# A change to a kernel

A Trainium2 kernel in Tile. Each change is traced through the code before it is run; then its result is given, and at the end why.

## The inputs

From the reference program:

~~~python
D_MODEL = 1024
BATCH = 1
SEQ = 1024
DEPTH = 1
CHUNK = 64
Q_BLOCK = 128
NORM_EPS = 1e-6
MLA_HEADS = 8
MLA_Q_RANK = 384
MLA_KV_RANK = 256
MLA_NOPE = 64
MLA_ROPE = 32
MLA_QK_DIM = MLA_NOPE + MLA_ROPE
MLA_V = 64
ROPE_THETA = 10000.0
FOX_HEADS = 8
FOX_HEAD_DIM = 64
FOX_WIDTH = FOX_HEADS * FOX_HEAD_DIM
SSM_HEADS = 16
SSM_HEAD_DIM = 64
SSM_INNER = SSM_HEADS * SSM_HEAD_DIM
SSM_GROUPS = 2
SSM_STATE = 128
SSM_CONV = 4
SSM_XBC = SSM_INNER + 2 * SSM_GROUPS * SSM_STATE
D_FF = 2816
FFN_CONV = 3
N_BRANCH = 3
MLA_OUT = MLA_HEADS * MLA_V
MLA_IN = MLA_Q_RANK + MLA_KV_RANK + MLA_ROPE
FOX_IN = 3 * FOX_WIDTH + FOX_HEADS
SSM_IN = SSM_INNER + SSM_XBC + SSM_HEADS
GATE_IN = N_BRANCH * D_MODEL
D_IN = MLA_IN + FOX_IN + SSM_IN + GATE_IN
kernel_name = "hybrid_mla_fox_ssd_gated_block"
~~~

The reference program's inputs, by name, type and shape:

~~~text
x: float32 [1, 1024, 1024]
positions: int32 [1, 1024]
norm_mix_g: float32 [1, 1024]
w_in: float32 [1, 1024, 7864]
b_gate: float32 [1, 3072]
mla_q_norm_g: float32 [1, 384]
mla_w_uq: float32 [1, 384, 768]
mla_kv_norm_g: float32 [1, 256]
mla_w_ukv: float32 [1, 256, 1024]
mla_q_gain: float32 [1, 96]
mla_k_gain: float32 [1, 96]
fox_q_gain: float32 [1, 64]
fox_k_gain: float32 [1, 64]
fox_b_f: float32 [1, 8]
ssm_conv_w: float32 [1, 4, 1536]
ssm_conv_b: float32 [1, 1536]
ssm_dt_bias: float32 [1, 16]
ssm_A_log: float32 [1, 16]
ssm_D: float32 [1, 16]
ssm_norm_g: float32 [1, 1024]
w_br_mla: float32 [1, 512, 1024]
w_br_fox: float32 [1, 512, 1024]
w_br_ssm: float32 [1, 1024, 1024]
w_out: float32 [1, 1024, 1024]
norm_ffn_g: float32 [1, 1024]
ffn_w_up: float32 [1, 1024, 5632]
ffn_conv_w: float32 [1, 3, 5632]
ffn_conv_b: float32 [1, 5632]
ffn_w_down: float32 [1, 2816, 1024]
~~~

## The kernel

This version passes the check below. Parts that the changes do not touch are left out, as marked.

~~~python
import math
from contextlib import ExitStack
import numpy as np
import concourse.bass as bass
import concourse.tile as tile
from concourse import mybir
from concourse.masks import make_identity
from concourse._compat import with_exitstack
F32 = mybir.dt.float32
F32R = mybir.dt.float32r
BF16 = mybir.dt.bfloat16
I32 = mybir.dt.int32
# ... lines 13 to 15 left out
PSUM = bass.MemoryType.PSUM
DRAM = bass.MemoryType.DRAM
P = 128
D = 1024
S = 1024
NT = S // P
NK = D // P
# ... lines 23 to 29 left out
NFH = NFF // 2
def f32(ap):
    return ap.bitcast(F32)
@with_exitstack
def block_kernel(ctx: ExitStack, tc: tile.TileContext, x, positions, norm_mix_g, w_in, b_gate,
# ... lines 35 to 39 left out
    V, A, G, T, SY = nc.vector, nc.scalar, nc.gpsimd, nc.tensor, nc.sync
    def TP(name, bufs, **kw):
        if kw.get("space") != DRAM:
            kw["reuse_waits"] = "tile"
        return tc.tile_pool(name=name, bufs=bufs, **kw)
# ... lines 45 to 53 left out
    def scratch(shape, name, dt=F32):
        return dp.tile(shape, dt, name=name, tag=name)
# ... lines 56 to 62 left out
    g_d = [scratch([NK, P, S], f"g_d{b}") for b in range(3)]
    att_d = [scratch([512, S], f"att_d{b}") for b in range(2)]
    cum_d = scratch([2, P, P], "cum_d")
    ys_d = scratch([NK, P, S], "ys_d")
# ... lines 67 to 80 left out
    G.affine_select(out=tri, in_=ones, compare_op=ALU.is_ge, fill=0.0, base=0,
                    pattern=[[1, P]], channel_multiplier=-1)
    strict = const([P, P], F32, "strict")
    G.affine_select(out=strict, in_=ones, compare_op=ALU.is_gt, fill=0.0, base=0,
                    pattern=[[-1, P]], channel_multiplier=1)
    mssd = const([P, 4, P], BF16, "mssd")
    G.memset(mssd, 0.0)
    G.affine_select(out=mssd, in_=mssd, compare_op=ALU.is_ge, fill=NEG, base=0,
                    pattern=[[0, 4], [1, P]], channel_multiplier=-1)
    mfox = const([P, P], BF16, "mfox")
    G.memset(mfox, 0.0)
    G.affine_select(out=mfox, in_=mfox, compare_op=ALU.is_ge, fill=NEG, base=0,
                    pattern=[[-1, P]], channel_multiplier=1)
# ... lines 94 to 96 left out
    def bcast(src, n, name, pool=None):
# ... lines 98 to 103 left out
    pc_n = const([P, NK], F32, "pc_n")
# ... lines 105 to 109 left out
    def uid(s):
        cnt[0] += 1
        return f"{s}_{cnt[0]}"
    def split(h, l, src, he=None, le=None):
        he = he or A
        le = le or V
        i = A.activation(h, src, AF.Copy) if he is A else he.tensor_copy(h, src)
        return i, le.tensor_sub(l, src, f32(h))
    def rsqrt(pool, y, v, n):
        yi = pool.tile([P, n], I32, name=uid("rs_i"), tag="rs_i")
        V.tensor_single_scalar(yi, v.bitcast(I32), 1, op=ALU.logical_shift_right)
# ... lines 121 to 123 left out
        for _ in range(3):
# ... lines 125 to 131 left out
    def mm3(ps, lh, ll, rh, rl, nk):
        n = 3 * nk
        i = 0
        for k in range(nk):
            for a, b in ((lh, rh), (lh, rl), (ll, rh)):
                T.matmul(ps, a(k), b(k), start=(i == 0), stop=(i == n - 1))
                i += 1
# ... lines 139 to 142 left out
    def norm_tile(pool, tag, spool, psp, xt, gbc, h, l, t, ptag):
# ... lines 144 to 149 left out
        A.activation(xn, xt, AF.Square, accum_out=ss)
# ... lines 151 to 158 left out
        half, c0 = t // 4, (t % 4) * P
        for g in range(2):
            pt = psp.tile([P, 4, P], F32, name=uid("pt"), tag=ptag, bufs=2)
# ... lines 162 to 164 left out
            hs = h[half][:, 4 * g:4 * g + 4, c0:c0 + P]
# ... lines 166 to 169 left out
    def tok(hl, t):
        half, c0 = t // 4, (t % 4) * P
# ... lines 172 to 175 left out
    psp = pjp.enter_context(TP("psb", 1, space=PSUM))
    def acc(name="acc", tag="mm"):
        return psp.tile([P, 512], F32, name=uid(name), tag=tag, bufs=4 if tag == "mm" else 2)
    def tps(shape=None):
        return psp.tile(shape or [P, 4, P], F32, name=uid("tp"), tag="tp", bufs=2)
# ... lines 181 to 234 left out
        V.scalar_tensor_tensor(out=ra, in0=rc, scalar=-1.0, in1=rc, op0=ALU.mult, op1=ALU.max)
# ... lines 236 to 238 left out
        A.activation(cos, ra, AF.Sin, bias=hpi, scale=-1.0)
# ... lines 240 to 244 left out
        pt = psp.tile([P, 84], F32, name="pcp", tag="tp", bufs=2)
        T.transpose(pt, pr, ident[0:84, 0:84])
        A.activation(pc_g, pt, AF.Copy, scale=0.5)
# ... lines 248 to 257 left out
        pt = psp.tile([P, NK], F32, name="pcn", tag="tp", bufs=2)
        T.transpose(pt, pr, ident[0:NK, 0:NK])
        A.activation(pc_n, pt, AF.Copy)
        for col, src, sc in ((gq_col, mla_q_gain, 96.0 ** -0.5), (gk_col, mla_k_gain, 1.0)):
# ... lines 262 to 265 left out
        for col, src, sc in ((fq_col, fox_q_gain, 0.125), (fk_col, fox_k_gain, 1.0)):
# ... lines 267 to 292 left out
                raw = mp.tile([P, 1, 512], F32, name=uid("raw"), tag="raw", bufs=3)[:, 0, :]
# ... lines 294 to 303 left out
        def load_cols(k0, k1, c0=0, c1=672):
# ... lines 305 to 307 left out
                raw = mp.tile([P, 1, 672], F32, name=uid("raw"), tag="sq", bufs=1)
            else:
                raw = mp.tile([P, 1, 512], F32, name=uid("raw"), tag="raw", bufs=3)[:, :, 0:c1 - c0]
# ... lines 311 to 383 left out
            raw = fvp.tile([P, 2, 256], F32, name=uid("raw"), tag="vr", bufs=2)
# ... lines 385 to 397 left out
                raw = zrp.tile([P, 2, 512], F32, name=uid("raw"), tag="zr", bufs=4)
            else:
                raw = f32(fpl.tile([P, 2, 512], F32R, name=uid("raw"), tag=("wh", "wl")[k // 2 % 2]))
            SY.dma_start(raw, w_inv[:, k:k + 2, c0:c0 + 512])
            raws.append((k, raw))
    def heads_turn(t, qn, kn):
        for src, col, dsts in ((qn, gq_col, (q_h, q_l)), (kn, gk_col, (k_h, k_l))):
            for g in range(2):
# ... lines 406 to 409 left out
                sl = mp.tile([96, 4, P], F32R, name=uid("sl"), tag="sl")
# ... lines 411 to 415 left out
    with ExitStack() as pm:
# ... lines 417 to 431 left out
        for t in range(NT):
# ... lines 433 to 443 left out
            for i in range(2):
# ... lines 445 to 449 left out
                hs = slice(4 * i, 4 * i + 4)
# ... lines 451 to 492 left out
        k, raw = raws.pop(0)
# ... lines 494 to 499 left out
    for _ in range(NK // 2):
# ... lines 501 to 503 left out
    fpl = pfl.enter_context(TP("fill", 2, side="right"))
# ... lines 505 to 513 left out
    def ft(n, shape=(P, NT, 24), d=F32):
        return fp.tile(list(shape), d, name=n, tag=n)
# ... lines 516 to 520 left out
        V.scalar_tensor_tensor(out=yn, in0=yv, scalar=-1.0, in1=yv, op0=ALU.mult, op1=ALU.min)
# ... lines 522 to 531 left out
        V.scalar_tensor_tensor(out=q_, in0=q_, scalar=1.0, in1=s_, op0=ALU.add, op1=ALU.mult)
        V.tensor_scalar_max(mn[:, :, 8:24], yv[:, :, 8:24], 0.0)
        V.scalar_tensor_tensor(out=dt, in0=q_[:, :, 8:24], scalar=2.0, in1=mn[:, :, 8:24],
                               op0=ALU.mult, op1=ALU.add)
        V.tensor_scalar_min(mn[:, :, 0:8], yv[:, :, 0:8], 0.0)
        V.scalar_tensor_tensor(out=lf, in0=q_[:, :, 0:8], scalar=-2.0, in1=mn[:, :, 0:8],
                               op0=ALU.mult, op1=ALU.add)
# ... lines 539 to 543 left out
        V.scalar_tensor_tensor(out=dtA, in0=dt, scalar=-1.0,
                               in1=Ab.unsqueeze(1).to_broadcast([P, NT, 16]), op0=ALU.mult, op1=ALU.mult)
# ... lines 546 to 555 left out
        Fh, Fl = (fpl.tile([8, S], F32R, name=n, tag="t4", bufs=4) for n in ("Fh", "Fl"))
# ... lines 557 to 586 left out
        pt = tps([P, P])
# ... lines 588 to 591 left out
    with px:
# ... lines 593 to 605 left out
        waiting = []
        def turned(which, t, qn):
# ... lines 608 to 612 left out
            sl = xp.tile([P, 4, P], F32R, name=uid("fsl"), tag="fsl", bufs=2)
# ... lines 614 to 620 left out
        with tc.manual_schedule(engines={mybir.EngineType.PE, mybir.EngineType.DVE, mybir.EngineType.Activation}):
            for i, which in enumerate((3, 0, 1, 4)):
                wh, wl = w5[i]
                for t in range(NT):
# ... lines 625 to 635 left out
                    if waiting and waiting[0][0] <= units - 2:
                        turned(*waiting.pop(0)[1:])
# ... lines 638 to 644 left out
                    else:
# ... lines 646 to 656 left out
                        waiting.append((units, which, t, qn))
    pf.close()
    pjp.close()
    def load_w(pool, src, nk=NK, he=None, le=None):
        raw = pool.tile([P, nk, P], F32, name=uid("wr"), tag="wr")
        SY.dma_start(raw, src)
        h = pool.tile([P, nk, P], F32R, name=uid("wh"), tag="wh")
        l = pool.tile([P, nk, P], F32R, name=uid("wl"), tag="wl")
        split(h, l, raw, he, le)
        return h, l
# ... lines 667 to 682 left out
        if h is not None and any(e is h for e in queue):
            run_until(h[0])
    class Ring:
# ... lines 686 to 688 left out
        def get(self):
            pool, shape, dt, tag, bufs = self.a
# ... lines 691 to 697 left out
    def fill_load(c0):
        raw, rl = f_wr.get()
        SY.dma_start(raw, w_inv[:, :, c0:c0 + P])
        h, _ = f_wh.get()
        l, _ = f_wl.get()
        later(4.0, lambda: A.activation(h, raw, AF.Copy))
        rl[0] = later(5.3, lambda: V.tensor_sub(l, raw, f32(h)))
        return h, l, rl
    def conv_done(j, u, ul, t0):
        a, al = f_t4.get()
# ... lines 708 to 727 left out
        al[0] = step(1.0, out(512, S))
        ul[0] = step(0.0, lambda: SY.dma_start(xbc_d[j], u))
    def all_fill():
        conv = [("c", j, C_XBC + j * P) for j in range(12)]
        gates = [(b, j, C_G + b * D + j * P) for b in (1, 0, 2) for j in range(NK)]
        blocks = list(gates)
        for n in range(12):
            blocks.insert(20 * n // 11, conv[n])
        nxt = fill_load(blocks[0][2])
        for n, (kind, j, c0) in enumerate(blocks):
            wh, wl, rl = nxt
            if n + 1 < len(blocks):
                nxt = fill_load(blocks[n + 1][2])
            force(rl[0])
            u, ul = f_t4.get()
            for half in range(2):
                ps, pl = f_ps.get()
                hs = slice(512 * half, 512 * half + 512)
# ... lines 746 to 751 left out
                if kind == "c":
                    fn = lambda ps=ps, hs=hs, u=u: A.activation(u[:, hs], ps, AF.Copy)
                else:
                    fn = lambda ps=ps, hs=hs, u=u, r=8 * kind + j: A.activation(
                        u[:, hs], ps, AF.Tanh, bias=pc_g[:, r:r + 1], scale=0.5)
                pl[0] = later(1.4, fn)
                if half == 1:
                    if kind == "c":
                        conv_done(j, u, ul, 2.2)
                    else:
                        ul[0] = later(2.0, lambda u=u, g=g_d[kind][j]: SY.dma_start(g, u))
                yield 1.3
    fill = all_fill()
    owed = [0.0]
    def advance(gen):
        c = next(gen, None)
        if c is not None:
# ... lines 769 to 771 left out
    def merge(streams, fill_us):
        st = [[e[0], max(e[1], 0.01), 0.0, e[2] if len(e) > 2 else 0.0] for e in streams]
        owed[0] += fill_us
        if owed[0] > 0.65:
            st.append([fill, owed[0], 0.0, 0.0])
        while st:
            s_ = min(st, key=lambda e: e[3] + (1.0 - e[3]) * e[2] / e[1])
            if s_[0] is fill and s_[2] >= s_[1] - 0.65:
# ... lines 780 to 783 left out
            if c is None:
# ... lines 785 to 787 left out
    class Head:
        pass
    def load_head(pool, br, h):
        o = Head()
        o.br, o.h = br, h
        t = [pool.tile([P, S], F32R, name=uid(n), tag=n) for n in ("qk0", "qk1", "qk2", "qk3")]
# ... lines 794 to 800 left out
        for i, r, src in parts:
            n = src.shape[1]
            SY.dma_start(f32(t[i][r:r + n, :]), src[h])
# ... lines 804 to 813 left out
    def score_row(o, i, pn):
# ... lines 815 to 817 left out
        p_, _ = a_pm.get()
        nmx, _ = a_nmx.get()
        rs, rl = a_rs.get()
        pss = []
        qs = slice(i * P, i * P + P)
        for ci, (a, b) in enumerate(chunks):
            ps, pl = a_s.get()
            w = max(b - a, 256)
            last = ci == len(chunks) - 1
            for i_, (q_, k_) in enumerate(o.passes):
                T.matmul(ps[:, :w], q_[:, qs], k_[:, a:a + w], start=i_ == 0,
                         stop=not last and i_ == len(o.passes) - 1)
            if last:
                T.matmul(ps[:, b - a - P:b - a], identb, mask, start=False, stop=True)
            c = len(o.passes) * w / 2400
            later(c + 0.1, lambda ps=ps, ci=ci, a=a, b=b: V.reduce_max(
                nmx[:, ci:ci + 1], ps[:, :b - a], axis=AX, negate=True))
            pss.append((ps, pl))
            if not last:
# ... lines 837 to 844 left out
        def norm():
# ... lines 846 to 848 left out
            G.tensor_scalar(p_[:, 0:n * P], p_[:, 0:n * P], rs[:, 3:4], 0.0, op0=ALU.mult, op1=ALU.add)
        rl[0] = later(c + 2.6, norm)
        pn.append((p_, rl))
# ... lines 852 to 855 left out
    def values(o, jp, pn):
        po = o_acc[:, jp % 2, :]
        def pv(kp, th, tl):
            full = kp < jp
            k0, k1 = 2 * kp, 2 * kp + 1
            T.matmul(po, o.vv[:, k0, :], th[:, 0:256], start=kp == 0, stop=False)
# ... lines 862 to 868 left out
            T.matmul(po, o.vv[:, k0, :], tl[:, 0:256], start=False, stop=not full)
        def done():
            o1, l1 = a_o1.get()
            o2, l2 = a_o2.get()
            later(0.3, lambda: A.activation(o1, po[64:128, :], AF.Copy))
            o_last[jp % 2] = later(0.31, lambda: A.activation(o2, po[0:64, :], AF.Copy))
            def fin():
                V.tensor_add(o2, o2, o1)
                SY.dma_start(att_d[o.br][o.h * 64:o.h * 64 + 64, jp * 256:jp * 256 + 256], o2)
            l1[0] = l2[0] = later(2.2, fin)
        for _, rl in pn:
            force(rl[0])
        for kp in range(jp + 1):
# ... lines 882 to 887 left out
            th, _ = a_th.get()
            tl, _ = a_tl.get()
            c = 0.11 * off / P
            later(c + 0.05, lambda th=th, pt=pt, off=off: A.activation(th[:, :off], pt[:, :off], AF.Copy))
            pl[0] = later(c + 0.6, lambda th=th, tl=tl, pt=pt, off=off: V.tensor_sub(
                tl[:, :off], pt[:, :off], f32(th[:, :off])))
            pend.append((pv, kp, th, tl, pl, jp, done if kp == jp else None))
# ... lines 895 to 901 left out
    def run_pv():
        pv, kp, th, tl, pl, jp, done = pend.pop(0)
# ... lines 904 to 907 left out
        if done is not None:
# ... lines 909 to 915 left out
    with ExitStack() as pt__:
        atp = pt__.enter_context(TP("atp", 2))
        psp = pt__.enter_context(TP("psa", 1, space=PSUM))
        atp_lead = atp.tile([P, 64], F32, name="lead4", tag="lead4", bufs=1)
        a_pm = Ring(atp, [P, S], F32, "pm", 6)
# ... lines 921 to 924 left out
        a_s = Ring(psp, [P, 512], F32, "s", 3)
        a_tp = Ring(psp, [P, 512], F32, "tp", 2)
        o_acc = psp.tile([P, 2, 256], F32, name="o", tag="o")
        with tc.manual_schedule(engines={mybir.EngineType.PE, mybir.EngineType.DVE}):
# ... lines 929 to 931 left out
            heads = {0: load_head(atp, *names[0])}
            load_values(atp, heads[0])
            done = []
            for n in range(len(units) + 2):
                st, share = [], 0.0
                if n < len(units):
                    hn_, jp = units[n]
                    if jp == 0 and hn_ + 1 < 16:
                        heads[hn_ + 1] = load_head(atp, *names[hn_ + 1])
                    if jp == 3 and hn_ + 1 < 16:
                        load_values(atp, heads[hn_ + 1])
                    pn = []
                    done.append((heads[hn_], jp, pn))
                    share += cost_s(jp)
                    st.append((scores(heads[hn_], jp, pn), cost_s(jp, len(heads[hn_].passes))))
                if n >= 2:
                    share += cost_v(done[n - 2][1])
                    st.append((values(*done[n - 2]), cost_v(done[n - 2][1])))
# ... lines 950 to 955 left out
    with ExitStack() as ps__:
        pool = ps__.enter_context(TP("ssp", 2))
        psp = ps__.enter_context(TP("pss", 1, space=PSUM))
        Db = bcast(ssm_D[0], 16, "Db", pool)
        ind, _ = f_t4.get()
# ... lines 961 to 980 left out
        def load_xs(o, c):
            o.xs, _ = f_t4.get()
            o.xs = o.xs.rearrange("p (j s) -> p j s", j=8)
            SY.dma_start(o.xs, xbc_d[0:8, :, c * P:c * P + P].rearrange("j p s -> p j s"))
        def hb(t, c, hs=slice(0, 16)):
            return t[:, c, hs].unsqueeze(2).to_broadcast([P, hs.stop - hs.start, 64])
        def ssd_a(o, c):
# ... lines 988 to 991 left out
            for g in range(2):
                pt = psp.tile([P, 512], F32, name=uid("stp"), tag="ts", bufs=2)
                for j in range(4):
                    T.transpose(pt[:, j * P:j * P + P], o.xs[:, 4 * g + j, :], ident)
                A.activation(xT[:, 512 * g:512 * g + 512], pt, AF.Copy)
# ... lines 997 to 1003 left out
            split(o.xdt[:, :, 0:64], o.xdt[:, :, 64:128], xd)
# ... lines 1005 to 1010 left out
            for g in range(2):
                hs = slice(8 * g, 8 * g + 8)
                pcb = psp.tile([P, 512], F32, name=uid("pcb"), tag="seg", bufs=2)
# ... lines 1014 to 1017 left out
                A.activation(o.bT[:, g, :], pcb[:, P:2 * P], AF.Copy)
                yield 0.33
                for q in range(2):
                    pse = psp.tile([P, 512], F32, name=uid("pse"), tag="seg", bufs=2)
# ... lines 1022 to 1030 left out
                    split(Eh, El, E)
                    o.E.append((Eh, El))
                    yield 0.43
        def ssd_b(o, c, prev):
            zt, _ = f_t4.get()
            SY.dma_start(zt, z_d[c * P:c * P + P, :])
            for g in range(2):
                hs = slice(8 * g, 8 * g + 8)
                for q in range(2):
                    py = psp.tile([P, 4, P], F32, name=uid("py"), tag="py", bufs=2)
# ... lines 1041 to 1044 left out
                    h4 = slice(8 * g + 4 * q, 8 * g + 4 * q + 4)
# ... lines 1046 to 1048 left out
                if prev is not None:
                    po = psp.tile([P, 512], F32, name=uid("pof"), tag="ts", bufs=2)
                    T.matmul(po, o.bc[:, 2 + g, :], prev.hst[:, hs, :], start=True, stop=True)
                    tmp = pool.tile([P, 8, 64], F32, name=uid("yo"), tag="yo", bufs=1)
                    V.tensor_mul(tmp, po.rearrange("p (h d) -> p h d", d=64), hb(ea, c, hs))
                    V.tensor_add(o.y[:, hs, :], o.y[:, hs, :], tmp)
                    yield 0.86
            if c + 1 < NT:
                o.hst = pool.tile([P, 16, 64], F32, name=uid("hst"), tag="hst")
                for g in range(2):
                    hs = slice(8 * g, 8 * g + 8)
                    ps_ = psp.tile([P, 512], F32, name=uid("pst"), tag="ts", bufs=2)
                    T.matmul(ps_, o.bT[:, g, :], o.xdd[:, hs, :], start=True, stop=True)
                    psv = ps_.rearrange("p (h d) -> p h d", d=64)
                    if prev is None:
                        V.tensor_copy(o.hst[:, hs, :], psv)
                    else:
                        V.tensor_mul(o.hst[:, hs, :], prev.hst[:, hs, :], hb(cdec, c, hs))
                        V.tensor_add(o.hst[:, hs, :], o.hst[:, hs, :], psv)
                    yield 0.86
            yf = o.y.rearrange("p h d -> p (h d)")
            V.scalar_tensor_tensor(out=yf, in0=yf, scalar=0.5, in1=zt, op0=ALU.mult, op1=ALU.mult)
            o.yT = pool.tile([P, 8, P], F32, name=uid("yT"), tag="yT", bufs=1)
            ss = pool.tile([P, 1], F32, name=uid("yss"), tag="yss")
            A.activation(o.yT.rearrange("p j s -> p (j s)"), yf, AF.Square, accum_out=ss)
            v = pool.tile([P, 1], F32, name=uid("yv1"), tag="yv1")
            V.tensor_scalar(v, ss, 1.0 / D, EPS, op0=ALU.mult, op1=ALU.add)
            r = pool.tile([P, 1], F32, name=uid("yr1"), tag="yr1")
            rsqrt(pool, r, v, 1)
            A.activation(yf, yf, AF.Copy, scale=r)
        def ssd_c(o, c):
            yf = o.y.rearrange("p h d -> p (h d)")
            for g in range(2):
# ... lines 1082 to 1088 stand in the diff
            obj = {c: Head() for c in range(NT)}
            load_bc(obj[0], 0)
            seg_rows(0)
            for q in range(4):
                seg_cols(0, q)
            load_xs(obj[0], 0)
            merge([], 10.0)
            for c in range(NT + 2):
                st = []
                if c < NT:
                    st.append((ssd_a(obj[c], c), 3.26))
                if 0 <= c - 2 < NT:
                    st.append((ssd_c(obj[c - 2], c - 2), 0.88, 0.6 if c <= NT else 0.9))
                if 0 <= c - 1 < NT:
                    st.append((ssd_b(obj[c - 1], c - 1, obj.get(c - 2)), 6.6, 0.25 if c < NT else 0.1))
                merge(st, FILL_SSD[c])
            for _ in range(4):
# ... lines 1106 to 1157 stand in the diff
    def whl():
        turn[0] += 1
        pool, bufs = (fp3, 1) if turn[0] % 3 == 0 else (fpl, 2)
        return (pool.tile([P, NK, P], F32R, name=uid(n), tag=n, bufs=bufs) for n in ("wh", "wl"))
    pt3 = ExitStack()
    t3p = pt3.enter_context(TP("t3p", 1, side="right"))
    T3f = t3p.tile([P, 4, 512], F32, name="T3f", tag="T3f")
    psp = ctx.enter_context(TP("psf", 1, space=PSUM))
    h2h, h2l = mh, ml
    def norm2(t, xt):
        xn = fpl.tile([P, D], F32, name=uid("xn"), tag="t4", bufs=4)
        ss = t3p.tile([P, 1], F32, name=uid("nss"), tag="nss", bufs=2)
        A.activation(xn, xt, AF.Square, accum_out=ss)
        v = t3p.tile([P, 1], F32, name=uid("nv"), tag="nv", bufs=2)
        V.tensor_scalar(v, ss, 1.0 / D, EPS, op0=ALU.mult, op1=ALU.add)
        r = t3p.tile([P, 1], F32, name=uid("nr"), tag="nr", bufs=2)
        rsqrt(t3p, r, v, 1)
        V.scalar_tensor_tensor(out=xn, in0=xt, scalar=r, in1=gff, op0=ALU.mult, op1=ALU.mult)
        half, c0 = t // 4, (t % 4) * P
        cs = slice(c0, c0 + P)
        pts = []
        for g in range(2):
            pt = psp.tile([P, 4, P], F32, name=uid("pt"), tag="mm", bufs=2)
# ... lines 1181 to 1183 left out
            pts.append(pt)
            if half == 0 or g == 1:
                hs = h2h[half][:, 4 * g:4 * g + 4, cs]
                A.activation(hs, pt, AF.Copy)
                V.tensor_sub(h2l[half][:, 4 * g:4 * g + 4, cs], pt, f32(hs))
        if half == 1:
            b12 = xrp.tile([P, 4, P], F32, name=uid("b12"), tag="b12", bufs=1)
            A.activation(b12, pts[0], AF.Copy)
# ... lines 1192 to 1195 left out
            hs = h2h[1][:, 0:4, cs]
            A.activation(hs, b12, AF.Copy)
            V.tensor_sub(h2l[1][:, 0:4, cs], b12, f32(hs))
    upv = ffn_w_up[0].rearrange("(k p) c -> p k c", p=P)
    def raws(i):
        out_ = []
        if i % 2 and i > 1:
            two = t3p.tile([P, 2, NK, P], F32, name=uid("wr2"), tag="T3f")
        for n, j in enumerate((i, i + NFF)):
            if i % 2 and i > 1:
                raw = two[:, n]
            else:
                raw = fpl.tile([P, NK, P], F32, name=uid("wr"), tag="wr", bufs=2)
            SY.dma_start(raw, upv[:, :, j * P:j * P + P])
            out_.append(raw)
        return out_
    def halves(raw, n=NK):
        if n == 4:
            h, l = (upb.tile([P, n, P], F32R, name=uid(t), tag=t) for t in ("h22", "l22"))
        else:
# ... lines 1216 to 1228 stand in the diff
    FIRST = 4
    order2 = tc.manual_schedule(engines={mybir.EngineType.PE})
    order2.__enter__()
    po_ = ExitStack()
    ops = [po_.enter_context(TP(f"op{i}", 1)) for i in range(5)]
    wov = w_out[0].rearrange("(k p) c -> p k c", p=P)
    oh, ol = [], []
    for nh in range(2):
        hl = []
        for kk in range(2):
            h, l = (ops[4 if nh else 2 * kk + i].tile([P, 4, 512], F32R, name=uid(n), tag=f"{n}{nh}{kk}")
                    for i, n in enumerate(("woh", "wol")))
            hl.append((h, l))
            for k in range(0, 4, 2):
                late = nh == 0 and kk == 1
                raw = fpl.tile([P, 2, 512], F32, name=uid("raw"), tag="t4" if late else "wr", bufs=4 if late else 2)
                SY.dma_start(raw, wov[:, 4 * kk + k:4 * kk + k + 2, 512 * nh:512 * nh + 512])
                if nh == 0:
                    for i in range(2):
                        e = split(h[:, k + i, :], l[:, k + i, :], raw[:, i, :])
                    if kk == 0 and k == 2:
                        pass
                else:
                    split(h[:, k:k + 2, :], l[:, k:k + 2, :], raw)
        oh.append([hl[k // 4][0][:, k % 4, :] for k in range(NK)])
        ol.append([hl[k // 4][1][:, k % 4, :] for k in range(NK)])
    xrp = po_.enter_context(TP("x2p", 1))
    gff = bcast(norm_ffn_g[0], D, "gff", xrp)
    x2r = [None] * NT
    first = {}
    FORDER = (1, 2, 0, 3)
    units = [(t, nh) for nh in range(2) for t in range(3)] + [(t, nh) for t in range(3, NT) for nh in range(2)]
    head = [psp.tile([P, 512], F32, name=uid("wo"), tag="up", bufs=6) for _ in range(3)]
    def wo_part(p, t, nh, k0, k1):
        th, tl = tok(mh, t), tok(ml, t)
        for k in range(k0, k1):
# ... lines 1265 to 1268 left out
    for t, nh in units:
        ns = slice(512 * nh, 512 * nh + 512)
        if nh == 0 and 4 <= t < 4 + FIRST:
            n = FORDER[t - 4]
            if n == 0:
                r0 = raws(pairs[0])
                raw = r0[0]
            else:
                raw = fpl.tile([P, NK, P], F32, name=uid("wr"), tag="t4", bufs=4)
                SY.dma_start(raw, upv[:, :, pairs[n] * P:pairs[n] * P + P])
            first[n] = halves(raw) if n < 3 else raw
        if nh == 0:
            x2r[t] = xrp.tile([P, D], F32, name=uid("x2"), tag="x2", bufs=4)
            SY.dma_start(x2r[t], x[0, t * P:(t + 1) * P, :])
        early = nh == 0 and t < 3
        p = head[t] if early else psp.tile([P, 512], F32, name=uid("wo"), tag="up", bufs=6)
        wo_part(p, t, nh, 4 if early else 0, NK)
        V.tensor_add(x2r[t][:, ns], p, x2r[t][:, ns])
        if nh == 1:
# ... lines 1288 to 1295 stand in the diff
    def p1(n):
        a_[n] = bank("ua")
        product(a_[n], first[n], 0, *B11)
    for n in FORDER[:3]:
        p1(n)
    norm2(NT - 1, x2r[NT - 1])
    po_.close()
    pcb = ExitStack()
# ... lines 1304 to 1314 stand in the diff
        A.activation(done_[n][:, 512:], a_[n], AF.Copy)
    def p2(n):
        product(a_[n], first[n], 4, *B21, first=False)
        A.activation(done_[n][:, 0:512], a_[n], AF.Copy)
    for n in FORDER[:3]:
        keep_p1(n)
    p2(1)
    hB = halves(r0[1])
    p2(2)
    cbp = pcb.enter_context(TP("cb", 1))
    cbh = cbp.tile([P, 12, 512], F32R, name="cbh", tag="cbh")
    cbl = cbp.tile([P, 12, 512], F32R, name="cbl", tag="cbl")
    upa = pcb.enter_context(TP("upa", 1))
    T2, T3, T4 = [(rows(cbh, k), rows(cbl, k)) for k in (0, 4, 8)]
    tf = [T3f[:, k, :] for k in range(4)]
    def t_split(t):
        for k in range(4):
            i = A.activation(t[0][k], tf[k], AF.Copy)
            if t is not T3:
# ... lines 1334 to 1343 left out
    def tmp(name, bufs=1):
        return upa.tile([P, 512], F32, name=uid(name), tag=name, bufs=bufs)
    def finish_pair(i, cg, cv):
        av = []
        for j, c in ((i, cg), (i + NFF, cv)):
            a = fpl.tile([P, S], F32, name=uid("fa"), tag="t4", bufs=4)
            A.activation(a, c, AF.Identity, bias=pc_f2[:, 44 + j:45 + j], scale=pc_f2[:, j:j + 1])
            for d in (1, 2):
                w = pc_f1[:, 44 * (2 - d) + j:44 * (2 - d) + j + 1]
                V.scalar_tensor_tensor(out=a[:, d:], in0=c[:, :S - d], scalar=w, in1=a[:, d:],
                                       op0=ALU.mult, op1=ALU.add)
            av.append(a)
# ... lines 1356 to 1358 left out
    b0 = bank("ub")
    product(b0, hB, 0, *B11)
    f1 = tmp("e5")
    A.activation(f1, b0, AF.Copy)
    p2(0)
    t_split(T3)
    product(b0, hB, 4, *B21, first=False)
    cv = fpl.tile([P, S], F32, name=uid("cv"), tag="t4", bufs=4)
    A.activation(cv[:, 0:512], b0, AF.Copy)
    t_sums(True)
    c0_ = bank("uc")
    product(c0_, first[0], 0, *T1)
    first[3] = halves(first[3])
    product(c0_, first[0], 4, *B22, first=False)
# ... lines 1373 to 1375 left out
    d0 = bank("ud")
    product(d0, hB, 0, *T1)
    product(d0, hB, 4, *B22, first=False)
    p2(3)
    V.tensor_add(done_[0][:, 512:], c0_, done_[0][:, 512:])
    V.tensor_add(cv[:, 512:], d0, f1)
    plain = (pairs[0], done_[0], cv)
    for n, i in list(enumerate(pairs))[1:]:
        early = n < FIRST
        ri, rj = raws(i)
        if early:
            cg = done_[n]
        else:
            hA = halves(ri)
            cg = upb.tile([P, S], F32, name=uid("cg"), tag="cg", bufs=FIRST)
            a0 = bank("ua")
            product(a0, hA, 0, *B11)
            A.activation(cg[:, 512:], a0, AF.Copy)
        e1 = cg[:, 512:]
        S12, S34 = sums(ri, rj)
        hS12 = halves(S12)
        hS34 = halves(S34)
        h22 = halves(rj[:, 4:8, :], 4)
# ... lines 1399 to 1401 left out
        else:
            b0 = bank("ub")
            product(b0, hS12, 4, *T2)
        if not early:
            product(a0, hA, 4, *B21, first=False)
        c0_ = bank("uc")
        product(c0_, hS12, 0, *T1)
        if n == 1:
            b0 = bank("ub")
            product(b0, hS12, 4, *T2)
        d0 = bank("ud")
        product(d0, hS34, 0, *T3)
        e5 = tmp("e5")
        A.activation(e5, c0_, AF.Copy)
        e7 = tmp("e7")
        A.activation(e7, d0, AF.Copy)
        product(c0_, hS34, 4, *B22, first=False)
        if n == 1:
            finish_pair(*plain)
        X = tmp("X", 2)
        V.tensor_add(X, b0, e1)
        product(d0, h22, 0, *T4, first=False)
        cv = fpl.tile([P, S], F32, name=uid("cv"), tag="t4", bufs=4)
        if not early:
            A.activation(cg[:, 0:512], a0, AF.Copy)
        Y = tmp("Y")
        G.tensor_add(Y, e5, e7)
        G.tensor_add(cv[:, 512:], X, Y)
        V.tensor_add(cg[:, 512:], c0_, X)
        V.tensor_add(cv[:, 0:512], d0, X)
# ... lines 1432 to 1434 left out
    wsrc = {"P1": lambda k: wd[k, :, 0:512], "P2": lambda k: wd[k + NFH, :, 0:512],
# ... lines 1436 to 1443 left out
    def load_step(n):
        name, k = steps[n // NFH], n % NFH
        early = n < EARLY
        if early:
            h, l = (e.rearrange("p k s -> p (k s)") for e in whl())
            raw = fpl.tile([P, S], F32, name=uid("dr"), tag="wr" if n < 2 else "t4", bufs=2 if n < 2 else 4)
        else:
            h, l = (dr[0].tile([P, S], F32R, name=uid("dr"), tag=t, bufs=5) for t in ("dh", "dl"))
            raw = dr[0].tile([P, S + 512], F32, name=uid("dr"), tag="dr", bufs=5)
        x0, w0, *x1 = (raw[:, 512 * i:512 * i + 512] for i in range(2 if early else 3))
        src = raw[:, 0:S]
        if name == "P5":
            kept[k] = sp[0].tile([P, S], F32, name=uid("sk"), tag=f"sk{k}")
        if name in ("P5", "P6"):
            src = kept[k]
            w0 = src[:, 512:]
        blocks = {"P1": ((0, 0),), "P2": ((0, 1),), "P5": ((1, 0), (1, 1)), "P6": ((0, 0),), "P3": ((0, 1),),
                  "P7": ((0, 0), (1, 0)), "P4": ((1, 1),)}[name]
        for x_, rc in zip((x0, *x1), blocks):
            SY.dma_start(x_, ablock(*rc, k))
        SY.dma_start(w0, wsrc[name](k))
        if name == "P5":
            G.tensor_add(src[:, 0:512], x0, x1[0])
        elif name == "P6":
            G.tensor_sub(src[:, 0:512], src[:, 0:512], x0)
# ... lines 1469 to 1472 left out
        split(h, l, src)
# ... lines 1474 to 1478 left out
    dr[0] = ctx.enter_context(TP("dr", 1))
    sp[0] = ctx.enter_context(TP("sk", 1))
    ep = ctx.enter_context(TP("ep", 1))
    def group(name):
        out_ = []
        for m in range(4):
            tg, bf = ("mm", 2) if m < 2 and name != "P5" else ("up", 6)
            out_.append(psp.tile([P, 512], F32, name=uid("dn"), tag=tg, bufs=bf))
# ... lines 1487 to 1497 left out
    for pi, name in enumerate(steps):
# ... lines 1499 to 1501 left out
        ps = banks[{"P2": "P1", "P3": "P5", "P7": "P6", "P4": "P6"}.get(name, name)]
# ... lines 1503 to 1508 left out
        for k in range(NFH):
            n = pi * NFH + k
            if n >= EARLY:
                loaded.append(load_step(n))
# ... lines 1513 to 1518 left out
            for m, j in todo:
                h, l = loaded[pi * NFH + j]
                ts_ = slice(m * P, m * P + P)
                for q, (a, b) in enumerate(((h, h), (h, l), (l, h))):
                    T.matmul(ps[m], a[:, ts_], b[:, 512:], start=first_ and j == 0 and q == 0,
                             stop=j == NFH - 1 and q == 2, skip_group_check=not first_)
        for m in range(4):
            if name == "P1":
                A.activation(X_[m], ps[m], AF.Copy)
            elif name == "P6":
                V.tensor_add(X_[m], ps[m], X_[m])
            elif name == "P5":
                A.activation(Y_[m], ps[m], AF.Copy)
            elif name == "P2":
                V.tensor_add(res[m], ps[m], res[m])
                store(res[m], m, *rc)
            elif name == "P3":
                V.tensor_add(res[m], ps[m], res[m])
                G.tensor_add(res[m], res[m], X_[m])
                store(res[m], m, *rc)
            elif name == "P7":
                V.tensor_add(Y_[m], ps[m], Y_[m])
# ... lines 1541 to 1543 left out
            else:
                V.tensor_add(res[m], ps[m], X_[m])
                store(res[m], m, *rc)
    order2.__exit__(None, None, None)
_INS = ['x', 'positions', 'norm_mix_g', 'w_in', 'b_gate', 'mla_q_norm_g', 'mla_w_uq', 'mla_kv_norm_g',
        'mla_w_ukv', 'mla_q_gain', 'mla_k_gain', 'fox_q_gain', 'fox_k_gain', 'fox_b_f', 'ssm_conv_w',
        'ssm_conv_b', 'ssm_dt_bias', 'ssm_A_log', 'ssm_D', 'ssm_norm_g', 'w_br_mla', 'w_br_fox',
        'w_br_ssm', 'w_out', 'norm_ffn_g', 'ffn_w_up', 'ffn_conv_w', 'ffn_conv_b', 'ffn_w_down']
_OUTS = [((1, 1024, 1024), 'float32')]
def kernel(**inputs):
# ... lines 1554 to 1559 left out
    for name in _INS:
        a = np.ascontiguousarray(inputs[name])
        arrays[f"in_{name}_dram"] = a
        args.append(nc.dram_tensor(f"in_{name}_dram", a.shape, _mybir.dt.from_np(a.dtype), kind="ExternalInput").ap())
    for i, (shape, dtype) in enumerate(_OUTS):
        d = _mybir.dt.from_np(np.dtype(dtype))
        args.append(nc.dram_tensor(f"out_{i}_dram", shape, d, kind="ExternalOutput").ap())
# ... lines 1567 to 1570 left out
~~~

## The check

Each version is built for the chip and then run in the instruction-level simulator with its race detector on. The run must end, and the outputs must be finite and agree with the reference within bounds. A version can fail by a data race, a semaphore race, a deadlock, NaN or inf, wrong values, a read of memory that it has not written, or a refusal by the build. The simulator fills memory that was never written with NaN and refuses most reads of bytes that still belong to an earlier tile. Tile gives a tile its slot at its first write; tiles of one tag take their slots in the order in which the code first writes them, while other ready work may be reordered; a deadlock over slots is found when the kernel is built.

## Change 1, to the kernel above

~~~diff
--- before.py
+++ after.py
@@ -1082,7 +1082,8 @@
                 pt = psp.tile([P, 512], F32, name=uid("stp"), tag="ts", bufs=2)
                 for j in range(4):
                     T.transpose(pt[:, j * P:j * P + P], yf[:, (4 * g + j) * P:(4 * g + j + 1) * P], ident)
-                A.activation(o.yT[:, 4 * g:4 * g + 4, :], pt.rearrange("p (j s) -> p j s", j=4), AF.Copy)
+                for j in range(4 * g, 4 * g + 4):
+                    A.activation(o.yT[:, j, :], pt[:, j % 4 * P:j % 4 * P + P], AF.Copy, scale=pc_n[:, j:j + 1])
                 yield 0.44
             SY.dma_start(ys_d[:, :, c * P:c * P + P].rearrange("j p s -> p j s"), o.yT)
         with tc.manual_schedule(engines={mybir.EngineType.PE}):
@@ -1106,52 +1107,191 @@
                 if advance(fill) is None:
                     break
     mix.close()
+    def product(ps, hl, k0, rh, rl, first=True):
+        n = 0
+        for k in range(4):
+            h, l = hl[0][:, k0 + k, :], hl[1][:, k0 + k, :]
+            for a, b in ((h, rh[k]), (h, rl[k]), (l, rh[k])):
+                T.matmul(ps, a, b, start=first and n == 0, stop=n == 11, skip_group_check=not first)
+                n += 1
+    def rows(t, k0):
+        return [t[:, k0 + k, :] for k in range(4)]
+    def weight_sums(S12, S34, ri, rj):
+        G.tensor_add(S12[:, 0:4, :], rj[:, 0:4, :], rj[:, 4:8, :])
+        G.tensor_sub(S12[:, 4:8, :], S12[:, 0:4, :], ri[:, 0:4, :])
+        G.tensor_sub(S34[:, 0:4, :], ri[:, 0:4, :], rj[:, 0:4, :])
+        G.tensor_sub(S34[:, 4:8, :], ri[:, 4:8, :], S12[:, 4:8, :])
     with ExitStack() as pe_:
+        slots = [pe_.enter_context(TP(f"slot{i}", 1)) for i in range(4)]
         mgs = [pe_.enter_context(TP(f"mg{i}", 1)) for i in range(4)]
-        mp_ = pe_.enter_context(TP("mgp", 1))
+        trp = pe_.enter_context(TP("tr", 1))
         psp = pe_.enter_context(TP("pse", 6, space=PSUM))
         merged = [mgs[j // 2].tile([P, S], F32, name=f"mg{j}", tag=f"mg{j}") for j in range(NK)]
+        def slot(i, shape, d=F32R):
+            return slots[i].tile(shape, d, name=uid("op"), tag="op", bufs=4)
         while advance(fill) is not None:
             pass
         run_until(clk[0] + 100.0)
         mh, ml = alloc_hn()
-        for b, wsrc, nk in ((1, w_br_fox, 4), (0, w_br_mla, 4), (2, w_br_ssm, 8)):
-            ah, al = [], []
-            for k in range(nk):
-                raw = fpl.tile([P, S], F32, name=uid("ar"), tag="t4", bufs=4)
-                SY.dma_start(raw, ys_d[k] if b == 2 else att_d[b][k * P:k * P + P, :])
-                h = mp_.tile([P, S], F32R, name=uid("ah"), tag="ah", bufs=8)
-                l = mp_.tile([P, S], F32R, name=uid("al"), tag="al", bufs=8)
-                if b == 2:
-                    A.activation(h, raw, AF.Copy, scale=pc_n[:, k:k + 1])
-                    V.scalar_tensor_tensor(out=l, in0=raw, scalar=pc_n[:, k:k + 1], in1=f32(h),
-                                           op0=ALU.mult, op1=ALU.subtract)
-                else:
-                    split(h, l, raw)
-                ah.append(h)
-                al.append(l)
-            wv = wsrc[0].rearrange("(k p) c -> p k c", p=P)
-            for j in range(NK):
-                wh, wl = load_w(fpl, wv[:, :, j * P:j * P + P], nk)
-                g = fpl.tile([P, S], F32, name=uid("gl"), tag="t4", bufs=4)
-                SY.dma_start(g, g_d[b][j])
-                for half in range(2):
-                    hs = slice(512 * half, 512 * half + 512)
-                    ps = psp.tile([P, 512], F32, name=uid("ybr"), tag="half")
-                    mm3(ps, lambda k: wh[:, k, :], lambda k: wl[:, k, :],
-                        lambda k: ah[k][:, hs], lambda k: al[k][:, hs], nk)
-                    m = merged[j][:, hs]
-                    V.scalar_tensor_tensor(out=m if b == 1 else g[:, hs], in0=g[:, hs], scalar=1.0, in1=ps,
-                                           op0=ALU.add, op1=ALU.mult)
-                    if b == 0:
-                        G.tensor_add(m, m, g[:, hs])
-                    if b == 2:
-                        V.tensor_add(m, m, g[:, hs])
-                        i0 = A.activation(mh[half][:, j, :], m, AF.Copy, scale=0.5)
-                        i1 = V.scalar_tensor_tensor(out=ml[half][:, j, :], in0=m, scalar=0.5,
-                                                    in1=f32(mh[half][:, j, :]), op0=ALU.mult, op1=ALU.subtract)
-                        if j == NK - 1 and half == 0:
-                            last = (i0, i1)
+        where = {4: (0, 0), 2: (0, 4), 1: (1, 0), 3: (1, 4)}
+        tsum = {i: (rows(mh[a], k), rows(ml[a], k)) for i, (a, k) in where.items()}
+        MANUAL = {mybir.EngineType.PE, mybir.EngineType.DVE, mybir.EngineType.Activation}
+        pieces = {}
+        def sums_load(n):
+            k, q = n // 4, n % 4 * P
+            r = pieces[n] = trp.tile([P, 4, P], F32, name=uid("tr"), tag="tr", bufs=3)
+            for i in range(2):
+                SY.dma_start(r[:, 2 * i:2 * i + 2, :],
+                             ys_d[k + 4 * i].rearrange("p (h c) -> p h c", h=2)[:, :, q:q + P])
+            G.tensor_sub(r[:, 0:2, :], r[:, 1:4:2, :], r[:, 0:2, :])
+        def sums_dst(n, a):
+            k, q = n // 4, n % 4 * P
+            return mh[1 - a][:, k:k + 5:4, q:q + P], ml[1 - a][:, k:k + 5:4, q:q + P]
+        def sums_take(n, a):
+            r = pieces[n]
+            if a:
+                V.tensor_sub(r[:, 3, :], r[:, 3, :], r[:, 0, :])
+                V.tensor_sub(r[:, 2, :], r[:, 2, :], r[:, 3, :])
+            split(*sums_dst(n, a), r[:, 2 * a:2 * a + 2, :])
+        def tok_block(k, half, sl, raw=None):
+            if raw is None:
+                raw = fpl.tile([P, 2, 512], F32, name=uid("ar"), tag="t4", bufs=4)
+            SY.dma_start(raw, ys_d[k:k + 2, :, 512 * half:512 * half + 512].rearrange("k p c -> p k c"))
+            h, l = slot(sl, [P, 2, 512]), slot(sl, [P, 2, 512])
+            split(h, l, raw)
+            return [(h[:, i, :], l[:, i, :]) for i in range(2)]
+        def whole(b, k):
+            raw = fpl.tile([P, S], F32, name=uid("ar"), tag="t4", bufs=4)
+            SY.dma_start(raw, att_d[b][k * P:k * P + P, :])
+            h, l = slot(2 * (1 - b), [P, S]), slot(2 * (1 - b) + 1, [P, S])
+            split(h, l, raw)
+            return h, l
+        wvs = [w[0].rearrange("(k p) c -> p k c", p=P) for w in (w_br_mla, w_br_fox, w_br_ssm)]
+        def weights(s):
+            return load_w(fpl, wvs[1 - s // NK][:, :, s % NK * P:s % NK * P + P], 4)
+        heads = {1: [whole(1, k) for k in range(4)], 0: []}
+        ready = {0: weights(0)}
+        blocks = []
+        order1 = tc.manual_schedule(engines=MANUAL)
+        order1.__enter__()
+        for s in range(2 * NK):
+            b, j = 1 - s // NK, s % NK
+            if s + 1 < 2 * NK:
+                ready[s + 1] = weights(s + 1)
+            g = fpl.tile([P, S], F32, name=uid("gl"), tag="t4", bufs=4)
+            SY.dma_start(g, g_d[b][j])
+            sums_load(s)
+            if s:
+                sums_take(s - 1, 0)
+            wh, wl = ready.pop(s)
+            for half in range(2):
+                hs = slice(512 * half, 512 * half + 512)
+                ps = psp.tile([P, 512], F32, name=uid("ybr"), tag="half")
+                mm3(ps, lambda k: wh[:, k, :], lambda k: wl[:, k, :],
+                    lambda k: heads[b][k][0][:, hs], lambda k: heads[b][k][1][:, hs], 4)
+                m = merged[j][:, hs]
+                V.scalar_tensor_tensor(out=m if b == 1 else g[:, hs], in0=g[:, hs], scalar=1.0, in1=ps,
+                                       op0=ALU.add, op1=ALU.mult)
+                if b == 0:
+                    G.tensor_add(m, m, g[:, hs])
+                if half == 0 and s:
+                    sums_take(s - 1, 1)
+                if half == 0 and 2 <= s < 6:
+                    heads[0].append(whole(0, s - 2))
+                if half == 0 and 9 <= s < 13:
+                    blocks += tok_block(2 * (s - 9), 0, (s - 9) // 2)
+        for a in range(2):
+            sums_take(2 * NK - 1, a)
+        def halfbank():
+            return psp.tile([P, 512], F32, name=uid("ybr"), tag="half")
+        def rounded(js, half):
+            for j in js:
+                m = merged[j][:, 512 * half:512 * half + 512]
+                A.activation(mh[half][:, j, :], m, AF.Copy, scale=0.5)
+                V.scalar_tensor_tensor(out=ml[half][:, j, :], in0=m, scalar=0.5, in1=f32(mh[half][:, j, :]),
+                                       op0=ALU.mult, op1=ALU.subtract)
+        def operand(raw):
+            h, l = (fpl.tile([P, NK, P], F32R, name=uid(n), tag=n) for n in ("wh", "wl"))
+            split(h, l, raw)
+            return h, l
+        def add(o, src, c, half):
+            hs = slice(512 * half, 512 * half + 512)
+            V.scalar_tensor_tensor(out=o.g[c][:, hs], in0=o.g[c][:, hs], scalar=1.0, in1=src,
+                                   op0=ALU.add, op1=ALU.mult)
+            V.tensor_add(merged[c][:, hs], merged[c][:, hs], o.g[c][:, hs])
+        def pair_raws(j):
+            o = Head()
+            o.j, o.r = j, [fpl.tile([P, NK, P], F32, name=uid("wr"), tag="wr") for _ in range(2)]
+            for r, c in zip(o.r, (j, j + 4)):
+                SY.dma_start(r, wvs_ssm[:, :, c * P:c * P + P])
+            return o
+        def pair_sums(o):
+            o.S12, o.S34 = (fpl.tile([P, NK, P], F32, name=uid(n), tag="t4", bufs=4) for n in ("S12", "S34"))
+            weight_sums(o.S12, o.S34, *o.r)
+        def first_operands(o):
+            o.hA = operand(o.r[0])
+            o.h22 = last22[:, 0:4, :], last22[:, 4:8, :]
+            split(*o.h22, o.r[1][:, 4:8, :])
+        wvs_ssm = wvs[2]
+        o = pair_raws(0)
+        pair_sums(o)
+        temps = [slot(3, [P, 2, 512], F32) for _ in range(3)]
+        (e1, f), (e5, X), (Y, _) = ([t[:, i, :] for i in range(2)] for t in temps)
+        last22 = slot(3, [P, NK, P])
+        first_operands(o)
+        Y11, Y21 = ([[blk[i] for blk in blocks[4 * n:4 * n + 4]] for i in range(2)] for n in range(2))
+        for j in range(4):
+            tail = j == 3
+            a0, d0, c0_, b0 = (halfbank() for _ in range(4))
+            product(a0, o.hA, 0, *Y11)
+            A.activation(e1, a0, AF.Copy)
+            if tail:
+                order1.__exit__(None, None, None)
+                order1 = tc.manual_schedule(engines={mybir.EngineType.PE})
+                order1.__enter__()
+            o.g = {}
+            for c in (j, j + 4):
+                o.g[c] = fpl.tile([P, S], F32, name=uid("gl"), tag="t4", bufs=4)
+                SY.dma_start(o.g[c], g_d[2][c])
+            o.hS12 = operand(o.S12)
+            product(d0, o.h22, 0, *tsum[4])
+            A.activation(f, d0, AF.Copy)
+            if j == 0:
+                last = [tok_block(k, 1, 2, t) for k, t in zip((4, 6), temps[1:])]
+                Y22 = [[blk[i] for blk in last[0] + last[1]] for i in range(2)]
+            product(a0, o.hA, 4, *Y21, first=False)
+            o.hS34 = operand(o.S34)
+            add(o, a0, j, 0)
+            if tail:
+                rounded(range(4), 0)
+            else:
+                nxt = pair_raws(j + 1)
+                pair_sums(nxt)
+            product(c0_, o.hS12, 0, *tsum[1])
+            A.activation(e5, c0_, AF.Copy)
+            G.tensor_sub(Y, e5, f)
+            product(b0, o.hS12, 4, *tsum[2])
+            V.tensor_add(X, b0, e1)
+            if tail:
+                rounded((4, 5, 6), 0)
+            else:
+                first_operands(nxt)
+            product(c0_, o.hS34, 4, *Y22, first=False)
+            V.tensor_add(e1, c0_, X)
+            add(o, e1, j, 1)
+            if tail:
+                rounded(range(4), 1)
+            product(d0, o.hS34, 0, *tsum[3], first=False)
+            V.tensor_add(e5, d0, X)
+            G.tensor_add(Y, Y, e5)
+            add(o, e5, j + 4, 0)
+            if tail:
+                rounded((7,), 0)
+            add(o, Y, j + 4, 1)
+            if not tail:
+                o = nxt
+        rounded(range(4, NK), 1)
+        order1.__exit__(None, None, None)
     psg.close()
     fp3 = ctx.enter_context(TP("fill3", 1, side="right"))
     turn = [0]
@@ -1216,13 +1356,6 @@
             h, l = whl()
         split(h, l, raw)
         return h, l
-    def product(ps, hl, k0, rh, rl, first=True):
-        n = 0
-        for k in range(4):
-            h, l = hl[0][:, k0 + k, :], hl[1][:, k0 + k, :]
-            for a, b in ((h, rh[k]), (h, rl[k]), (l, rh[k])):
-                T.matmul(ps, a, b, start=first and n == 0, stop=n == 11, skip_group_check=not first)
-                n += 1
     def bank(name):
         return psp.tile([P, 512], F32, name=uid(name), tag="up", bufs=6)
     pairs = list(range(NFF))
@@ -1288,8 +1421,6 @@
             SY.dma_start(x2_d[t], x2r[t])
             if t > 0:
                 norm2(t - 1, x2r[t - 1])
-    def rows(t, k0):
-        return [t[:, k0 + k, :] for k in range(4)]
     B11, B21 = [(rows(h2h[0], k), rows(h2l[0], k)) for k in (0, 4)]
     T1, B22 = [(rows(h2h[1], k), rows(h2l[1], k)) for k in (0, 4)]
     a_, done_ = {}, {}
@@ -1304,11 +1435,8 @@
     upb = pcb.enter_context(TP("upb", 1))
     def sums(ri, rj):
         S12 = upb.tile([P, NK, P], F32, name=uid("S12"), tag="S12")
-        G.tensor_add(S12[:, 0:4, :], rj[:, 0:4, :], rj[:, 4:8, :])
-        G.tensor_sub(S12[:, 4:8, :], S12[:, 0:4, :], ri[:, 0:4, :])
         S34 = upb.tile([P, NK, P], F32, name=uid("S34"), tag="S34")
-        G.tensor_sub(S34[:, 0:4, :], ri[:, 0:4, :], rj[:, 0:4, :])
-        G.tensor_sub(S34[:, 4:8, :], ri[:, 4:8, :], S12[:, 4:8, :])
+        weight_sums(S12, S34, ri, rj)
         return S12, S34
     def keep_p1(n):
         done_[n] = upb.tile([P, S], F32, name=uid("cg"), tag="cg", bufs=FIRST)
~~~

### Trace

1. The diff, hunk by hunk.
- `ssd_c`: one ACT copy of `pt` becomes four, each with `scale=pc_n[:, j:j+1]`, into `o.yT[:, j, :]`.
- `product` and `rows` move up; `weight_sums` is new and `sums` calls it.
- The branch stage gets pools `slot0..3` (tag `op`, bufs 4) and `tr` (bufs 3); `mg0..3` stay and `mgp` is gone. PSUM tag `half` keeps 6.
- Fox and MLA run as a 16-trip loop `s`. SSM runs as four column pairs with seven products each; `mh`/`ml` hold token sums first.
- The second `product`, the second `rows` and the body of `sums` go.

2. Scale in `ssd_c`. Was `pc_n` applied elsewhere, so that it now counts twice or never? The old readers `A.activation(h, raw, AF.Copy, scale=pc_n[:, k:k+1])` and its DVE partner are removed. For g=1, j runs 4..7, `j % 4 * P` gives 0,128,256,384, and feature block j pairs with column j. `pc_n` is written in the setup. Each block is scaled exactly once.

3. Space. Slots: four pools of 4 × 4 KiB = 64 KiB; `mg` 32 KiB; `tr` 3 × 2 KiB = 6 KiB, so 102 KiB against the old 96. With `fpl` (wr 8, wh 8, wl 8, t4 16 = 40 KiB) and `mh`/`ml` (64 KiB) the sum is 206 KiB = 210,944 bytes plus constants. Is that over? The Trainium skill's SBUF page gives about 208 KiB usable, and the constants could cross it. The passing code's FFN stage holds 40 + 64 + fill3 8 + T3f 8 + cb 48 + upa 10 + upb (4+4+16+4 = 28) = 206 KiB, plus the same constants and small `t3p` tiles. The new peak is thus no larger than a peak already built. Which other pools are open is in left-out lines. PSUM stays at 6 banks for `half`.

4. Token sums. `sums_load(n)` at n=0: r0=B11, r1=B12 from `ys_d[0]`, r2=B21, r3=B22 from `ys_d[4]`, columns 0:128 of each half. `G.tensor_sub(r[:, 0:2, :], r[:, 1:4:2, :], r[:, 0:2, :])` gives r0=B12−B11=T1 and r1=B22−B12=T3. Does the overlap hurt? r1 is read as in0 in the first 128 elements and overwritten only in the second 128, by an ascending walk. GpSimd cores keep to their own partitions, and all operands are SBUF.
`sums_take(n, 1)`: r3=B22−T1=T2, r2=B21−T2. r0 must still be T1: `a=0` only reads it.
Destinations: a=0 writes `mh[1]` rows k and k+4 (T1 at (1,0), T3 at (1,4)); a=1 writes `mh[0]` rows k (B21−T2) and k+4 (T2). `where` says 4:(0,0), 2:(0,4), 1:(1,0), 3:(1,4). At n=15, k=3, the slice 3:8:4 gives rows 3, 7 and q=384. All match. Trips s=1..15 take 0..14 and the lines after the loop take 15, so all 16 pieces are written before any product reads them.

5. Fox/MLA loop. s=0..7 has b=1, `wvs[1]`=fox; s=8..15 has b=0, `wvs[0]`=mla. `whole(1,k)` fills slots 0 and 1; `whole(0,k)` at s=2..5 fills slots 2 and 3. `tok_block` at s=9,10 writes four tiles in slot 0, at s=11,12 four in slot 1. Their predecessors' last matmuls are at s=7, emitted earlier. On three manually ordered engines a deadlock needs a slot whose last reader comes later in the text. `wh`: s and s+1 live, bufs 2, and s−1 is finished. `tr`: two live of 3. `t4`: `g` plus one raw. None blocks.

6. Algebra of the pairs. A11, A12 are column j rows 0:4, 4:8; A21, A22 column j+4. `weight_sums` gives S1=A21+A22, S2=S1−A11, S3=A11−A21, S4=A12−S2.
- a0 = A11·B11, saved in `e1`, then + A12·B21 = C11, added at (j, 0).
- d0 = A22·(B21−T2) = f.
- c0_ = S1·T1, saved in `e5`; `Y` = e5−f.
- X = S2·T2 + e1.
- c0_ += S4·B22, e1 = c0_+X = C12, added at (j, 1).
- d0 += S3·T3, e5 = d0+X = C21, added at (j+4, 0).
- Y = P5−f+X+P7+f = P5+X+P7 = C22, added at (j+4, 1).
The identities hold, and the signs agree with T4 = B21−T2.

7. PSUM accumulation. `product(d0, ..., first=False)` and its like resume after an ACT read. The skill's PSUM page says that ACT and DVE accesses leave the bits alone and that a `first_mm` clears only its own bank. Each tile is one bank, so c0_ and b0 starting in between do not clear d0's bits. Four banks per trip out of 6 fit. No GpSimd operand here is in PSUM: `G.tensor_sub(Y, e5, f)` and `G.tensor_add(Y, Y, e5)` are all SBUF.

8. Slot counts in the pair loop, j=0.
- wr: two raws live; `pair_raws(1)` follows their last reads (`pair_sums`, `first_operands`).
- t4: S12, S34, then g, g: 4 of 4. `operand(o.S12)` and `operand(o.S34)` precede `pair_sums(nxt)`, so two are free; the next g pair comes after the old adds.
- wh/wl: hA, hS12; hS34 follows `product(a0, o.hA, 4, ...)`; the next hA follows `product(b0, o.hS12, 4, ...)`; the next hS12 follows the last use of hS34. Always 2 of 2.
- slot 3: `last22` plus three temps, 4 of 4, after head 0's four low parts. Slot 2: four tiles of `tok_block(k, 1, 2, t)` for k=4,6.
The counts are tight but every predecessor is finished in text order.

9. Do the temps used as raw collide? The DMAs land in temps[1] and temps[2]. Live at that point are `e1` and `f`, both in temps[0]. `e5`, `X`, `Y` are written afterwards, once the splits have read them. `Y22` lists k=4..7 of half 1 = B22. `Y11` = blocks k 0..3, `Y21` = k 4..7 of half 0. The unused `_` half is never read after the split.

10. `last22` is rewritten by `first_operands(nxt)` after `product(d0, o.h22, 0, ...)`; it is the same tile, so the write waits on that read.

11. Tail, j=3: does `rounded` destroy sums still needed? `rounded(range(4), 0)` writes `mh[0]` rows 0:4 (tsum[4]), read just before by d0. Rows 4,5,6 of `mh[0]` come after `product(b0, ..., *tsum[2])`. `mh[1]` rows 0:4 come after c0_ read tsum[1]. Row 7 comes last in half 0, after the e5 add. `mh[1]` rows 4..7 follow the tsum[3] product. Each merged block is complete: columns 4,5,6 from j=0..2, column 3 by `add(o, a0, j, 0)`. Leaving the manual order for ACT and DVE changes only scheduling; the dependencies remain tracked.

12. Names. `product` and `rows` precede their uses, and `wvs_ssm` and `last22` exist before the calls. `last` now names blocks; no printed later line reads the former pair, and left-out lines cannot be checked. FFN `sums` writes the same four slices.

13. Weighing. No fault follows from the printed lines. The riskiest new access is the overwriting of `mh`/`ml` sums by `rounded` at the tail, closed by its place after `product(b0, o.hS12, 4, *tsum[2])` and its fellows. Residual risk lies in space and in unseen uses of `last`. The forecast is that the version passes.

Verdict before the run: it passes the check (chance of passing: 83 in 100).

### Result

The version passed the check.

## Why change 1 passed

A near version deadlocked:

~~~text
DeadlockException: Deadlock detected!
Tile wr_4493_14369 (needed by I-14371, InstDMACopy from kernel.py::1225) is waiting for a slot of tag 'wr' of pool 'fill' (bufs=2); all of that tag's slots are held by wr_4467_14295, wr_4492_14368.
Tile wh_4490_14348 (needed by I-14350, InstActivation from kernel.py::116) is waiting for a slot of tag 'wh' of pool 'fill' (bufs=2); all of that tag's slots are held by wh_4468_14298, wh_4474_14312.
Tile gl_4497_14406 (needed by I-14407, InstDMACopy from kernel.py::1231) is waiting for a slot of tag 't4' of pool 'fill' (bufs=4); all of that tag's slots are held by S34_4473_14307, gl_4470_14302, gl_4471_14304, gl_4496_14404.
[cut]
~~~

From that version to this one (the hunks that bear on the fault; 3 others are left out):

~~~diff
--- before.py
+++ after.py
@@ -1226,74 +1227,69 @@
             return o
         def pair_sums(o):
-            o.g = {}
-            for c in (o.j, o.j + 4):
-                o.g[c] = fpl.tile([P, S], F32, name=uid("gl"), tag="t4", bufs=4)
-                SY.dma_start(o.g[c], g_d[2][c])
             o.S12, o.S34 = (fpl.tile([P, NK, P], F32, name=uid(n), tag="t4", bufs=4) for n in ("S12", "S34"))
             weight_sums(o.S12, o.S34, *o.r)
+        def first_operands(o):
+            o.hA = operand(o.r[0])
+            o.h22 = last22[:, 0:4, :], last22[:, 4:8, :]
+            split(*o.h22, o.r[1][:, 4:8, :])
         wvs_ssm = wvs[2]
         o = pair_raws(0)
-        o.hA = operand(o.r[0])
         pair_sums(o)
-        o.hS12 = operand(o.S12)
-        prev = None
+        temps = [slot(3, [P, 2, 512], F32) for _ in range(3)]
+        (e1, f), (e5, X), (Y, _) = ([t[:, i, :] for i in range(2)] for t in temps)
+        last22 = slot(3, [P, NK, P])
+        first_operands(o)
+        Y11, Y21 = ([[blk[i] for blk in blocks[4 * n:4 * n + 4]] for i in range(2)] for n in range(2))
         for j in range(4):
             tail = j == 3
-            a0, c0_, d0, b0 = (halfbank() for _ in range(4))
-            product(a0, o.hA, 0, *[[blk[i] for blk in blocks[0:4]] for i in range(2)])
-            if prev:
-                V.tensor_add(e5, prev.d0, X)
-            else:
-                for k in (4, 6):
-                    blocks += tok_block(k, 1, 2)
-                (e1, X), (e5, e7), (Y, _) = ([t[:, i, :] for i in range(2)]
-                                             for t in (slot(3, [P, 2, 512], F32) for _ in range(3)))
-                last22 = slot(3, [P, NK, P])
-                Y11, Y21, Y22 = ([[blk[i] for blk in blocks[4 * n:4 * n + 4]] for i in range(2)] for n in range(3))
-            o.hS34 = operand(o.S34)
-            if prev:
-                add(prev, e1, prev.j, 1)
-                add(prev, Y, prev.j + 4, 1)
-                add(prev, e5, prev.j + 4, 0)
-            h22 = last22[:, 0:4, :], last22[:, 4:8, :]
-            split(*h22, o.r[1][:, 4:8, :])
+            a0, d0, c0_, b0 = (halfbank() for _ in range(4))
+            product(a0, o.hA, 0, *Y11)
+            A.activation(e1, a0, AF.Copy)
             if tail:
                 order1.__exit__(None, None, None)
                 order1 = tc.manual_schedule(engines={mybir.EngineType.PE})
                 order1.__enter__()
-            A.activation(e1, a0, AF.Copy)
+            o.g = {}
+            for c in (j, j + 4):
+                o.g[c] = fpl.tile([P, S], F32, name=uid("gl"), tag="t4", bufs=4)
+                SY.dma_start(o.g[c], g_d[2][c])
+            o.hS12 = operand(o.S12)
+            product(d0, o.h22, 0, *tsum[4])
+            A.activation(f, d0, AF.Copy)
+            if j == 0:
+                last = [tok_block(k, 1, 2, t) for k, t in zip((4, 6), temps[1:])]
+                Y22 = [[blk[i] for blk in last[0] + last[1]] for i in range(2)]
+            product(a0, o.hA, 4, *Y21, first=False)
+            o.hS34 = operand(o.S34)
+            add(o, a0, j, 0)
+            if tail:
+                rounded(range(4), 0)
+            else:
+                nxt = pair_raws(j + 1)
+                pair_sums(nxt)
             product(c0_, o.hS12, 0, *tsum[1])
             A.activation(e5, c0_, AF.Copy)
-            if tail:
-                rounded(range(3), 0)
-            else:
-                nxt = pair_raws(j + 1)
-            product(a0, o.hA, 4, *Y21, first=False)
-            add(o, a0, j, 0)
-            product(d0, o.hS34, 0, *tsum[3])
-            A.activation(e7, d0, AF.Copy)
-            G.tensor_add(Y, e5, e7)
-            if tail:
-                rounded((3, 4, 5, 6), 0)
-            else:
-                nxt.hA = operand(nxt.r[0])
-                pair_sums(nxt)
-            product(c0_, o.hS34, 4, *Y22, first=False)
+            G.tensor_sub(Y, e5, f)
             product(b0, o.hS12, 4, *tsum[2])
             V.tensor_add(X, b0, e1)
+            if tail:
+                rounded((4, 5, 6), 0)
+            else:
+                first_operands(nxt)
+            product(c0_, o.hS34, 4, *Y22, first=False)
             V.tensor_add(e1, c0_, X)
-            G.tensor_add(Y, X, Y)
-            if not tail:
-                nxt.hS12 = operand(nxt.S12)
-            product(d0, h22, 0, *tsum[4], first=False)
-            o.d0, prev = d0, o
+            add(o, e1, j, 1)
+            if tail:
+                rounded(range(4), 1)
+            product(d0, o.hS34, 0, *tsum[3], first=False)
+            V.tensor_add(e5, d0, X)
+            G.tensor_add(Y, Y, e5)
+            add(o, e5, j + 4, 0)
+            if tail:
+                rounded((7,), 0)
+            add(o, Y, j + 4, 1)
             if not tail:
                 o = nxt
-        V.tensor_add(e5, d0, X)
-        add(o, e5, 7, 0)
-        rounded((7,), 0)
-        add(o, e1, 3, 1)
-        add(o, Y, 7, 1)
-        rounded(range(NK), 1)
+        rounded(range(4, NK), 1)
         order1.__exit__(None, None, None)
     psg.close()
~~~

The risk is the two-slot `wh`/`wl` ring under hand-ordered PE, DVE and Activation streams.

In the near version at `j=0`, `wh_4468` is `o.hA` and `wh_4474` is `o.hS12`. `o.hS34 = operand(o.S34)` asks for `wh_4490`, and I-14350 is its Activation copy. It stands before `A.activation(e1, a0, AF.Copy)`. Freeing `wh_4468` needs `product(a0, o.hA, 4, *Y21, first=False)`. That product must wait for the `e1` copy to read `a0`, and the copy is behind I-14350 on Activation. The cycle closes.

The other two waits follow. The split of `o.r[1]` (`wr_4467`) also stands behind I-14350 on Activation, so `wr_4493` gets no slot. `S34_4473` is never split, and `pair_sums` there also takes two `gl` tiles, so `gl_4497` waits.

Here the `e1` copy comes directly after the first product, and `o.hS34 = operand(o.S34)` comes after the second `a0` product. The split of `o.r[1]` moved into `first_operands`, before `pair_raws(j + 1)`, and `pair_sums(nxt)` comes after both splits of the old sums. The slot counts are in the message; the ordered cycle is read from the code.

The trace in hindsight. The forecast was right. Step 8 decided it: "hS34 follows `product(a0, o.hA, 4, ...)`" is the order that the near version lacked, and its wr and t4 counts cover the message's other two waits. It did not spell out that the `e1` copy must also precede the new operand on Activation.

Step 3 left open which other pools are live, and step 12 left open hidden uses of `last`; the pass settles both for the build and the simulator. It also supports the algebra of step 6 and the resumed accumulation of step 7 there. A run on a chip: not run.

To carry over. When products are reordered under a manual engine order with a two-slot operand ring, check for each new operand that the last reader of the slot it takes, and every copy that reader waits for, comes earlier on the ordered engines.
